# A change to a kernel

A Trainium2 kernel in raw Bass for eight cores. Each change is traced through the code before it is run; then its result is given, and at the end why.

## The inputs

From the reference program:

~~~python
D_MODEL = 1024
BATCH = 8
SEQ = 4096
DEPTH = 2
DEC_BATCH = 8
DEC_SEQ = 32
PAST_LEN = 4096
CHUNK = 64
N_EVEN = (DEPTH + 1) // 2
N_ODD = DEPTH // 2
POOL_GROUPS = 4
POOL_WINDOWS = (2, 4, 8, 16)
POOL_WIDTH = D_MODEL // 2
POOL_GROUP_DIM = POOL_WIDTH // POOL_GROUPS
POOL_HIST = max(POOL_WINDOWS) - 1
ATT_WIDTH = D_MODEL // 2
ATT_HEADS = 8
ATT_HEAD_DIM = ATT_WIDTH // ATT_HEADS
LEFT_CHUNKS = 8
BAND = LEFT_CHUNKS * CHUNK
REL_CLIP = 128
ML_WIDTH = D_MODEL
ML_HEADS = 4
ML_HEAD_DIM = ML_WIDTH // ML_HEADS
EVEN_IN = 2 * POOL_WIDTH + 4 * ATT_WIDTH
ODD_IN = 5 * ML_WIDTH + 2 * ML_HEADS
RMS_EPS = 1e-6
LN_EPS = 1e-6
def setup_inputs(seed: int = 0) -> dict:
    key = jax.random.key(seed)
    ks = jax.random.split(key, 20)
    nrm = jax.random.normal
    f32 = jnp.float32
    cache_rows = min(BAND, PAST_LEN)
    b_i = 0.1 * nrm(ks[16], (N_ODD, ML_HEADS), f32)
    b_f = jnp.linspace(3.0, 6.0, ML_HEADS, dtype=f32)[None, :] + 0.1 * nrm(ks[17], (N_ODD, ML_HEADS), f32)
    return {
        "x_prompt": nrm(ks[0], (BATCH, SEQ, D_MODEL), f32),
        "x_sample": nrm(ks[1], (DEC_BATCH, DEC_SEQ, D_MODEL), f32),
        "cache_pool": nrm(ks[2], (N_EVEN, DEC_BATCH, POOL_HIST, POOL_WIDTH), f32),
        "cache_k": nrm(ks[3], (N_EVEN, DEC_BATCH, cache_rows, ATT_HEADS, ATT_HEAD_DIM), f32),
        "cache_v": nrm(ks[4], (N_EVEN, DEC_BATCH, cache_rows, ATT_HEADS, ATT_HEAD_DIM), f32),
        "state_C": 0.05 * nrm(ks[5], (N_ODD, DEC_BATCH, ML_HEADS, ML_HEAD_DIM, ML_HEAD_DIM), f32),
        "state_n": 0.5 * jnp.abs(nrm(ks[6], (N_ODD, DEC_BATCH, ML_HEADS, ML_HEAD_DIM), f32)),
        "state_m": nrm(ks[7], (N_ODD, DEC_BATCH, ML_HEADS), f32),
        "norm_pre": 1.0 + 0.05 * nrm(ks[8], (DEPTH, D_MODEL), f32),
        "norm_post": 1.0 + 0.05 * nrm(ks[9], (DEPTH, D_MODEL), f32),
        "w_in_even": nrm(ks[10], (N_EVEN, D_MODEL, EVEN_IN), f32) * D_MODEL ** -0.5,
        "w_pool_mix": nrm(ks[11], (N_EVEN, POOL_GROUPS, POOL_GROUP_DIM, POOL_GROUP_DIM), f32) * POOL_GROUP_DIM ** -0.5,
        "pool_scale": 1.0 + 0.1 * nrm(ks[12], (N_EVEN, POOL_WIDTH), f32),
        "rel_bias": 0.5 * nrm(ks[13], (N_EVEN, ATT_HEADS, 2 * REL_CLIP + 1), f32),
        "w_out_even": nrm(ks[14], (N_EVEN, POOL_WIDTH + ATT_WIDTH, D_MODEL), f32) * (POOL_WIDTH + ATT_WIDTH) ** -0.5,
        "w_in_odd": nrm(ks[15], (N_ODD, D_MODEL, ODD_IN), f32) * D_MODEL ** -0.5,
        "b_gate_odd": jnp.concatenate([b_i, b_f], axis=-1),
        "mlstm_norm": 1.0 + 0.05 * nrm(ks[18], (N_ODD, ML_WIDTH), f32),
        "w_out_odd": nrm(ks[19], (N_ODD, ML_WIDTH, D_MODEL), f32) * ML_WIDTH ** -0.5,
    }
~~~

## The kernel

This version passes the check below. Parts that the changes do not touch are left out, as marked.

~~~python
import numpy as np
from contextlib import ExitStack
import concourse.bass as bass
import concourse.mybir as mybir
from concourse.bass_utils import run_bass_kernel_spmd
F32 = mybir.dt.float32
BF16 = mybir.dt.bfloat16
ALU = mybir.AluOpType
AF = mybir.ActivationFunctionType
AX = mybir.AxisListType
D = 1024
T = 4096
NS = 32
NMT = 8
# ... lines 15 to 17 left out
class Sig:
# ... lines 19 to 24 left out
        self.layer = 0
# ... lines 26 to 30 left out
    def tick(self, *key):
        self.n += self.by
        self.marks[self.flat(key)] = self.n
        return self.sem, self.by
    def at(self, *key):
        if "second" not in self.marks:
            return self.sem, 1
        return self.sem, self.marks[self.flat(key)]
    def in_layer(self, layer, *key):
        if "second" not in self.marks:
            return self.sem, 1
        return self.sem, self.marks[(layer,) + self.flat(key)[1:]]
    def now(self):
        return self.sem, self.n
# ... lines 45 to 48 left out
    def wait_ge(self, sem, value):
        if self.met.get(sem.name, 0) < value:
            self.met[sem.name] = value
            self.e.wait_ge(sem, value)
class Banks:
    def __init__(self, marks, ring, layer=0):
        self.marks = marks
        self.layer = layer
        self.size = ring
        self.area = {}
        self.before = {}
# ... lines 60 to 62 left out
        self.before[key] = [self.held[a] for a in areas if a in self.held]
# ... lines 64 to 77 left out
SIGNALS = (
    "pe_hT", "pe_bank", "pe_S", "pe_pv", "pe_attT", "pe_out", "pe_kT", "pe_ro", "pe_upd", "pe_outT",
    "a_sq", "a_h", "a_bank", "a_tanh", "a_exp", "a_e4", "a_post", "a_kT", "a_m", "a_C", "a_hc", "a_ctr",
    "v_const", "v_e4", "v_hT", "v_V", "v_gate", "v_pool", "v_mix", "v_PT", "v_nrm", "v_atk", "v_att", "v_y", "v_res",
    "v_m", "v_wv", "v_S", "v_st", "v_C", "v_out", "v_oT", "v_sg",
# ... lines 83 to 94 stand in the diff
def parts(m, j):
    return [p for p in GROUPS[j] if m or p[0] >= 0]
def groups_of(m):
    return [(hp, j) for hp in range(4) for j in range(5) if parts(m, j)]
def l0_order(banks):
    order = []
    later = []
    def step(*s):
        order.append(s)
# ... lines 104 to 114 left out
        kind = item[0]
# ... lines 116 to 121 left out
        if kind in ("gp", "ga"):
# ... lines 123 to 133 left out
        items = []
# ... lines 135 to 138 left out
        for kind in ("k", "q", "u", "ga", "gp"):
# ... lines 140 to 147 left out
    def spread_pool(m, items):
        at = min(2, len(items))
        items.insert(at, ("call", ("pool", m)))
        for g in range(4):
            at = min(at + (2 if g < 3 else 5), len(items))
            items.insert(at, ("call", ("pooled", m, g)) + ((("hist", m),) if g == 3 and m < NMT - 1 else ()))
    def sample_items():
        items = [("pool_p", NMT - 1, 0), ("s_hT",)] + [("s_feat", kind) for kind in ("q", "k", "u", "ga", "gp")]
        items.append(("call", ("s_cv",)))
# ... lines 157 to 162 stand in the diff
    def round_items(r):
        items = []
        new = in_proj(r + 1) if r + 1 < NMT else []
# ... lines 166 to 183 left out
        if r >= 1:
            first = items.index(("hT", g0 + 3)) + 1 if r + 1 < NMT else 6 if r < NMT else 0
# ... lines 186 to 192 stand in the diff
    for g in (0, 1):
        step("sq", g)
        step("h", g)
# ... lines 196 to 198 left out
    for r in range(-1, NMT):
        items = round_items(r)
# ... lines 201 to 225 left out
            pending.append((r, hp, j))
        while items:
# ... lines 228 to 233 stand in the diff
    step("s_pool")
    for g in range(4):
        step("s_pooled", g)
# ... lines 237 to 240 left out
    items = round_items(NMT)
    for hp in range(4):
# ... lines 243 to 246 left out
        if hp < 3:
            banks.fill(("S", "s", hp + 1, 0), "S")
            step("s_qk", hp + 1)
# ... lines 250 to 255 stand in the diff
    while later:
        passed()
# ... lines 258 to 279 left out
def l1_order(banks):
    order = []
# ... lines 282 to 290 left out
    def put(s):
        kind = s[0]
        if kind in ("hT", "kT", "outT", "ctr", "cin"):
            banks.ring(s)
        elif kind in DENSE and s not in banks.area:
            lead(s)
        elif kind in ("S", "gT"):
            banks.fill(s, "S")
        elif kind == "ro":
            banks.fill(s, "ro")
        elif kind == "upd":
            banks.fill(s, "S" if s[2] % 2 else "upd")
        order.append(s)
        if kind in DENSE:
            passed()
        if kind == "gate":
            for n, name in ((1, "g1"), (2, "g2"), (9, "gT"), (10, "g4")):
                after(n, (name, s[1]))
        elif kind == "k" and s[2] == 1:
            after(1, ("kT", s[1]))
        elif kind == "z":
            after(1, ("zg", s[1], s[2]))
        elif kind == "upd" and s[2] % 2 == 1:
            nxt = pos(s[1]) + 1
            if s[1] != "s" and nxt < len(CHUNKS) and tile_of(CHUNKS[nxt]) == tile_of(s[1]):
                after(1, ("cb", CHUNKS[nxt], s[2] // 2))
        elif kind == "g4" and s[1] != "s" and s[1]:
            for hh in range(4):
                after(1 + hh // 2, ("cb", 4 * s[1], hh))
        elif kind == "out":
            after(1, ("y",) + s[1:])
            if s[2] == 1:
                after(1, ("rms", s[1]))
                after(3, ("res", s[1]))
# ... lines 325 to 327 left out
    def load(n):
        return [("ld", CHUNKS[n])] if n < len(CHUNKS) else []
    def prep(n, what):
        return [(what, CHUNKS[n])] if n < len(CHUNKS) else []
# ... lines 332 to 334 left out
        items = [("k", c, 0), ("k", c, 1), ("o", c, 0)]
# ... lines 336 to 342 left out
    def steps(c, p, pp, items):
# ... lines 344 to 356 left out
        if p is not None:
# ... lines 358 to 371 left out
            out[rest[1]][0].append(("hc", p, 1))
            for k in range(4):
# ... lines 374 to 388 stand in the diff
        items = dense(c, pp)
        at = steps(c, p, pp, items)
        for s in items:
            lead(s)
            for x in at[s][0]:
                put(x)
            put(s)
            for x in at[s][1]:
# ... lines 397 to 404 stand in the diff
            put(("hT", 0))
            order.extend(prep(3, "h") + load(5) + prep(4, "sq"))
            put(("hT", 1))
# ... lines 408 to 446 left out
def build_nc(marks):
    nc = bass.Bass("TRN2", target_bir_lowering=False)
    def din(name, shape):
        return nc.dram_tensor(name, shape, F32, kind="ExternalInput").ap()
    def dout(name, shape):
        return nc.dram_tensor(name, shape, F32, kind="ExternalOutput").ap()
    xp = din("xp", [T, D])
# ... lines 454 to 460 left out
    gpre = din("gpre", [128, 2, 8])
    gpost = din("gpost", [128, 2, D])
# ... lines 463 to 470 left out
    ident = din("ident", [128, 128])
    w1in = din("w1in", [128, 8, 5128])
    w1out = din("w1out", [128, 8, D])
    bgate = din("bgate", [128, 8])
    gmlT = din("gmlT", [128, 8])
    tri = din("tri", [128, 128])
# ... lines 477 to 490 left out
    x1d = nc.dram_tensor("x1d", [T, D], F32, kind="Internal").ap()
    x1sd = nc.dram_tensor("x1sd", [NS, D], F32, kind="Internal").ap()
    with ExitStack() as st:
# ... lines 494 to 502 stand in the diff
            for s in S.values():
                marks[("fence", layer, s.name)] = s.n
                s.layer = layer + 1
        with ExitStack() as st0:
            def sb0(name, shape, dt=F32):
                return st0.enter_context(nc.sbuf_tensor(name, shape, dt))
            def ps0(name, shape, dt=F32):
# ... lines 510 to 525 stand in the diff
            mixedT = sb0("mixedT", [128, 12, 512], BF16)
            ex = sb0("ex", [128, 3, 2, 512], BF16)
            tg = sb0("tg", [128, 2, 512])
            rr = sb0("rr", [128, 512])
            rcp = sb0("rcp", [128, 4, 2])
            atk = sb0("atk", [128, 2, 512], BF16)
# ... lines 532 to 540 stand in the diff
            corr_t = sb0("corr_t", [128, 4, 16])
            twos = sb0("twos", [128, 64], BF16)
            nhalf = sb0("nhalf", [128, 1])
            nb = sb0("nb", [128, 8, 2])
            ms = sb0("ms", [128, 40])
            rs = sb0("rs", [128, 40])
# ... lines 547 to 552 stand in the diff
            uTs = tg[:, 0, 128:320].rearrange("p (g t) -> p g t", g=4)
            qTs = tg[:, 0, 320:384].bitcast(BF16).rearrange("p (g t) -> p g t", g=4)
# ... lines 555 to 573 left out
            gs_all = [(m, hp, j) for m in range(NMT) for hp, j in groups_of(m)]
            ex_slot = {k: n % 3 for n, k in enumerate(gs_all)}
            ex_prev = {k: gs_all[n - 3] if n >= 3 else None for n, k in enumerate(gs_all)}
            def bank(key):
# ... lines 578 to 583 stand in the diff
                if g == 3:
                    return tA[:].rearrange("p a f -> p (a f)")[:, 0:D]
                return xr[:, g % 2, :]
# ... lines 587 to 590 left out
            def pe0(e):
# ... lines 592 to 601 left out
                def feat(key, out, kind, c, rhs):
                    co = W0_COL[kind] + c * 128
# ... lines 604 to 606 left out
                def tok(key, kind, lhs, nt):
                    co = W0_COL[{"kt": "k", "ut": "u"}.get(kind, kind)]
# ... lines 609 to 750 left out
            def act0(e):
# ... lines 752 to 766 left out
                for s in order:
# ... lines 768 to 840 left out
                    elif kind == "kTc":
                        q.wait_ge(*S["pe_hT"].at(s))
                        src = bank(s).bitcast(BF16).rearrange("p (k t) -> p k t", k=8)[:, 0:4, :]
# ... lines 844 to 847 left out
                    elif kind == "s_feat":
                        src = bank(s)[:, 0:4 * NS].rearrange("p (c t) -> p c t", c=4)
# ... lines 850 to 880 left out
            def dve0(e):
# ... lines 882 to 889 left out
                def pooled(m, g, ut, n, first):
                    w = POOLW[g]
                    last = ut[:, g, :]
                    if g < 2:
                        base, lo, k, i = 16 - (w - 1), -(w - 1), 1, 0
                        while k < w:
# ... lines 896 to 901 left out
                            last, base, k, i = tA[:, i % 2, :], 0, 2 * k, i + 1
                        q.wait_ge(*S["v_pool"].now())
                    else:
                        q.wait_ge(*S["g_sum"].at(m, g))
                        last = tB[:, 0 if g == 2 else 1, :]
# ... lines 907 to 935 left out
                    e.tensor_tensor(out=mixedT[:, 4 + hp, 0:NS], in0=pN[:, 0:NS], in1=rrs, op=ALU.mult).then_inc(*S["v_att"].tick("s", hp))
# ... lines 937 to 945 left out
                e.tensor_copy(out=identb[:], in_=identf[:]).then_inc(*S["v_const"].tick("identb"))
# ... lines 947 to 949 left out
                    e.tensor_scalar(out=pscale_t[:], in0=pscale_t[:], scalar1=0.5, scalar2=None, op0=ALU.mult).then_inc(*S["v_const"].tick("pscale"))
# ... lines 951 to 955 left out
                def gate(s):
# ... lines 957 to 969 left out
                def hT_out(key, out, nt, *ev):
                    q.wait_ge(*S["pe_hT"].at(key))
                    src = bank(key).bitcast(BF16).rearrange("p (k t) -> p k t", k=8)[:, :, 0:nt]
# ... lines 973 to 975 left out
                for s in order:
# ... lines 977 to 1013 left out
                    elif kind == "qk":
# ... lines 1015 to 1026 left out
                        e.tensor_tensor(out=x, in0=x, in1=t, op=ALU.mult).then_inc(*S["v_PT"].tick(s[1:]))
                    elif kind == "norm":
                        norm(*s[1:])
                    elif kind == "attT":
# ... lines 1031 to 1033 left out
                            q.wait_ge(*S["pe_out"].at("out", 4 * m - 5, 1))
                        e.tensor_copy(out=mixedT[:, att_chunk(m, hp), :], in_=bank(s).bitcast(BF16)[:, 0:512]).then_inc(*S["v_att"].tick(m, hp))
                        B.emptied(s, S["v_att"], m, hp)
# ... lines 1037 to 1047 stand in the diff
                        y(s[1], s[2], 128 if s[1] != "s" else NS)
                    elif kind == "s_hT":
                        q.wait_ge(*S["v_gate"].now())
                        hT_out(s, hTs[:, :, :], NS, "s")
                    elif kind == "s_feat" and s[1] in ("gp", "ga"):
                        q.wait_ge(*S["a_tanh"].at(s))
                        q.wait_ge(*S["v_nrm"].at("rg", NMT - 2, 3))
                        src = bank(s)[:, 0:4 * NS].rearrange("p (c t) -> p c t", c=4)
                        e.scalar_tensor_tensor(out=gpTs if s[1] == "gp" else gaTs, in0=tgs[:, 0 if s[1] == "gp" else 1, :, :], scalar=1.0, in1=src,
                                               op0=ALU.add, op1=ALU.mult).then_inc(*S["v_gate"].tick(s))
                        B.emptied(s, S["v_gate"], *s)
                    elif kind == "s_tok" and s[1] == "V":
                        q.wait_ge(*S["pe_bank"].at(s))
# ... lines 1061 to 1065 left out
                    elif kind == "s_mix":
                        q.wait_ge(*S["pe_bank"].at(s))
                        q.wait_ge(*S["v_gate"].at("s_feat", "gp"))
                        q.wait_ge(*S["pe_out"].at("out", 4 * NMT - 5, 1))
# ... lines 1070 to 1082 left out
                        e.tensor_tensor(out=x, in0=x, in1=ES[0:NS, h0:h0 + 2, 4, :], op=ALU.mult).then_inc(*S["v_PT"].tick("s", hp))
# ... lines 1084 to 1087 left out
            def pool0(e):
                q = Seq(e)
                def sums(m, g, ut, n):
# ... lines 1091 to 1094 left out
                    last = ut[:, g, :]
# ... lines 1096 to 1100 left out
                    while k < w:
# ... lines 1102 to 1107 left out
                        last, base, k, i = tB[:, i % 2, :], 0, 2 * k, i + 1
# ... lines 1109 to 1127 left out
                for kind in ("V", "k", "q", "u", "ga", "gp"):
                    co = W0_COL[kind]
# ... lines 1130 to 1135 left out
                e.dma_start(out=wmixb[:], in_=wmix).then_inc(*S["d_wmix"].tick(0))
                for s in order:
# ... lines 1138 to 1151 left out
                    elif s[0] == "s_x":
                        q.wait_ge(*S["a_h"].at(4 * NMT - 1))
                        e.dma_start(out=ckb, in_=ck.rearrange("(b p) f -> p b f", p=128)).then_inc(*S["d_ck"].tick(0))
                        rstd("s", NS, 32)
                    elif s[0] == "s_cv":
                        q.wait_ge(*S["pe_pv"].at(NMT - 2, 3, 4))
                        for blk in range(4):
# ... lines 1159 to 1168 stand in the diff
                        sums("s", 3, uTs, NS)
                    elif s[0] == "rms":
                        post("s", NS, 0)
                fence(q, 0)
            def sp0(e):
                q = Seq(e)
                for s in order:
                    kind = s[0]
                    if kind == "ld":
# ... lines 1178 to 1180 left out
                        e.dma_start(out=rows(g), in_=xp[g * 128:(g + 1) * 128, :]).then_inc(*rows_sig(g).tick(g))
                        if g == 0:
                            e.dma_start(out=identf[:], in_=ident).then_inc(*S["d_ident"].tick(0))
                            e.dma_start(out=gpre_t[:], in_=gpre).then_inc(*S["d_gpre"].tick(0))
                    if kind == "V" and s[1] == 0 and s[2] == 0:
                        for dst, src in ((pscale_t[:], pscale), (corr_t[:], corr), (gpost_t[:], gpost[:, 0, :])):
                            e.dma_start(out=dst, in_=src).then_inc(*S["d_const"].tick("all"))
                        e.dma_start(out=nb[:], in_=biasT[:, :, 2, 0:2]).then_inc(*S["d_small"].tick(0))
                        e.dma_start(out=maskf, in_=mask5[:, 0:5:4, :]).then_inc(*S["d_mask"].tick(0))
                        q.wait_ge(*S["d_wV"].at(0))
                        for p in range(2):
                            e.dma_start(out=biasf[:, 4 * p:4 * p + 4, :, :], in_=biasT[:, 4 * p:4 * p + 4, 0:2, :]).then_inc(*S["d_bias"].tick(p))
                    elif kind == "V" and s[1] == NMT - 1:
                        j = s[2]
                        q.wait_ge(*S["a_bank"].at(s))
                        e.dma_start(out=o_v_p[j * 128:(j + 1) * 128, :], in_=ostg[:, 0, :]).then_inc(*S["d_o0"].tick("v", j))
                    elif kind == "kt":
                        j = s[2]
                        q.wait_ge(*S["a_bank"].at(s))
                        e.dma_start(out=o_k_p[j * 128:(j + 1) * 128, :], in_=ostg[:, 1, :]).then_inc(*S["d_o1"].tick("k", j))
                    elif kind == "pool_p":
                        q.wait_ge(*S["a_bank"].at(s))
# ... lines 1203 to 1220 stand in the diff
                        q.wait_ge(*S["pe_bank"].at("pool_p", NMT - 1, 0))
                        e.dma_start(out=tA[0:15, 0, 0:512], in_=cpool).then_inc(*S["d_bias"].tick("cpool"))
                        e.dma_start(out=biasS_sb, in_=biasS.rearrange("p h d q -> p (h d q)")).then_inc(*S["d_bias"].tick("s"))
                    elif kind == "s_tok":
                        which = s[1]
                        q.wait_ge(*S["a_bank"].at(s))
                        if which == "ut":
                            e.dma_start(out=o_pool_s, in_=ostg[17:32, 0, :]).then_inc(*S["d_o0"].tick("pool_s"))
                        elif which == "kt":
                            e.dma_start(out=o_k_s, in_=ostg[0:NS, 1, :]).then_inc(*S["d_o1"].tick("k_s"))
                        else:
                            e.dma_start(out=o_v_s, in_=ostg[0:NS, 0, :]).then_inc(*S["d_o0"].tick("v_s"))
                    elif kind == "res":
                        q.wait_ge(*S["v_res"].at("s"))
                        e.dma_start(out=x1sd, in_=xr[0:NS, 0, :]).then_inc(*S["d_x1s"].tick("out"))
# ... lines 1236 to 1243 left out
        with ExitStack() as st1:
            def sb1(name, shape, dt=F32):
# ... lines 1246 to 1256 stand in the diff
            ktok = sb1("ktok", [128, 3, D], BF16)
            kT = sb1("kT1", [128, 2, 8, 128], BF16)
# ... lines 1259 to 1266 left out
            outm = sb1("outm", [128, D], BF16)
            outT = sb1("outT", [128, 8, 128], BF16)
            xq = sb1("xq1", [128, 2, D])
# ... lines 1270 to 1279 stand in the diff
            mall = sb1("mall", [4, 2, 5])
            Mt = sb1("Mt", [4, 4])
# ... lines 1282 to 1285 left out
            bgc = sb1("bgc", [36, 1])
# ... lines 1287 to 1308 left out
            def sl2(c):
                return pos(c) % 2
# ... lines 1311 to 1318 left out
            def par(r):
                return 1 if r == "s" else r % 2
            def pe1(e):
# ... lines 1322 to 1331 left out
                def project(s, half):
                    kind = s[0]
                    if half == 0:
# ... lines 1335 to 1344 stand in the diff
                            out, lhs, rhs = ring(s)[:, 0:n], W1["q"][:, kc, s[2] * 128:(s[2] + 1) * 128], hT[:, kc, 0:n]
                        elif kind == "gate":
                            n = 4 * 128 if s[1] != "s" else NS
                            out, lhs, rhs = ring(s)[0:36, 0:n], Wg[:, kc, :], hT[:, kc, 0:n]
                        else:
                            nt = rows_of(s[1])
                            t0 = in_tile(s[1]) * 128
                            lhs = outT[:, kc, 0:nt] if kind == "out" else hT[:, kc, t0:t0 + nt]
                            out, rhs = ring(s)[0:nt, :], W1[kind][:, kc, s[2] * 512:(s[2] + 1) * 512]
# ... lines 1354 to 1360 stand in the diff
                        project(s[1], 0)
                    elif kind in ("q", "gate", "k", "v", "o", "z", "out"):
# ... lines 1363 to 1371 left out
                    elif kind == "gT":
# ... lines 1373 to 1382 left out
                        e.matmul(out=pS[:, 32:32 + nj], lhsT=ones4[:, :], rhs=ddg[:].rearrange("p j h -> p (j h)")[:, 0:nj], start=True,
                                 stop=True).then_inc(*S["pe_S"].tick(s))
# ... lines 1385 to 1423 left out
                    elif kind == "cin":
# ... lines 1425 to 1434 left out
                        i.then_inc(*S["pe_bank"].tick(s))
                    elif kind == "ctr":
# ... lines 1437 to 1446 left out
                        i.then_inc(*S["pe_bank"].tick(s))
                fence(q, 1)
            def act1(e):
                q = Seq(e)
                def from_bank(key, out, src, scale=1.0):
                    q.wait_ge(*S["pe_bank"].at(key))
                    e.activation(out=out, in_=src, func=AF.Copy, scale=scale).then_inc(*S["a_bank"].tick(key))
                    B1.emptied(key, S["a_bank"], *key)
                for s in order1:
                    kind = s[0]
# ... lines 1457 to 1463 stand in the diff
                                     accum_out=ms[0:nt, pos(c):pos(c) + 1]).then_inc(*S["a_sq"].tick("l1", c))
                    elif kind == "h":
# ... lines 1466 to 1468 left out
                        if back(c, 2) is not None:
                            q.wait_ge(*S["pe_hT"].at("hT", back(c, 2)))
                        e.activation(out=h[0:nt, sl2(c), :], in_=xr[0:nt, sl2(c), :], func=AF.Copy, scale=rs[0:nt, pos(c):pos(c) + 1]).then_inc(*S["a_h"].tick("l1", c))
# ... lines 1472 to 1543 left out
                    elif kind == "out":
                        c, hf = s[1:]
                        nt = rows_of(c)
                        q.wait_ge(*S["pe_bank"].at(s))
                        q.wait_ge(*S["a_sq"].now())
                        q.wait_ge(*S["a_post"].now())
                        e.activation(out=junk[0:nt, 0:512], in_=ring(s)[0:nt, :], func=AF.Square, scale=1.0 / 32.0,
                                     accum_out=pms[0:nt, sl2(c), hf:hf + 1]).then_inc(*S["a_post"].tick("l1", c, hf))
                    elif kind == "ctr":
                        which, n = s[1:]
                        q.wait_ge(*S["pe_bank"].at(s))
# ... lines 1555 to 1563 left out
            def dve1(e):
                q = Seq(e)
# ... lines 1566 to 1578 stand in the diff
                        t0 = in_tile(c) * 128
                        q.wait_ge(*S["pe_hT"].at(s))
                        scaled_T(s, S["v_hT"], hT[:, :, t0:t0 + nt], nt, gpre_t[:, 1, :], "l1", c)
                    elif kind == "g1":
                        r = s[1]
                        n = 512 if r != "s" else NS
                        q.wait_ge(*S["pe_bank"].at("gate", r))
                        if tile_before(r) is not None:
                            q.wait_ge(*S["pe_S"].at("gT", tile_before(r)))
                        e.tensor_scalar(out=AC[:, 0, 0:n], in0=ring(("gate", r))[32:36, 0:n], scalar1=bgc[32:36, :], scalar2=None,
                                        op0=ALU.add).then_inc(*S["v_m"].tick("ig", r))
# ... lines 1590 to 1717 left out
                    elif kind == "outT":
# ... lines 1719 to 1722 left out
                        if back(c, 1) is not None:
                            q.wait_ge(*S["pe_bank"].at("out", back(c, 1), 1))
# ... lines 1725 to 1734 left out
                    elif kind == "res":
# ... lines 1736 to 1740 left out
                        q.wait_ge(*S["d_xq%d" % sl2(c)].at("l1", c))
                        e.scalar_tensor_tensor(out=x, in0=ysb[0:nt, :], scalar=prs[0:nt, sl2(c), 1:2], in1=x, op0=ALU.mult,
                                               op1=ALU.add).then_inc(*S["v_res"].tick("l1", c))
                    elif kind == "y":
                        c, hf = s[1:]
# ... lines 1746 to 1751 stand in the diff
                                        op=ALU.mult).then_inc(*S["v_y"].tick("l1", c, hf))
                        B1.emptied(key, S["v_y"], "l1", c, hf)
                    elif kind == "cin":
                        n = s[1]
                        q.wait_ge(*S["pe_bank"].at(s))
# ... lines 1757 to 1762 left out
            def pool1(e):
# ... lines 1764 to 1768 left out
                e.dma_start(out=Wg[:, :, 0:4], in_=w1in[:, :, 5124:5128]).then_inc(*S["d_w1g"].tick(0))
                e.dma_start(out=Wg[:, :, 32:36], in_=w1in[:, :, 5120:5124]).then_inc(*S["d_w1g"].tick(1))
                e.memset(mall[:, 0, 0:1], 0.0).then_inc(*S["g_set"].tick("m"))
                for s in order1:
# ... lines 1773 to 1788 left out
                    elif kind == "rms":
# ... lines 1790 to 1794 left out
                        e.tensor_tensor(out=a, in0=pms[0:nt, sl2(c), 0:1], in1=pms[0:nt, sl2(c), 1:2], op=ALU.add).then_inc(*S["g_prs"].tick("sum1", c))
                        q.wait_ge(*S["g_prs"].now())
                        e.tensor_scalar(out=a, in0=a, scalar1=EPS, scalar2=None, op0=ALU.add).then_inc(*S["g_prs"].tick("eps1", c))
                        q.wait_ge(*S["g_prs"].now())
# ... lines 1799 to 1811 stand in the diff
                fence(q, 1)
            def sp1(e):
                q = Seq(e)
                for s in order1:
                    kind = s[0]
                    if kind == "ld":
# ... lines 1818 to 1837 stand in the diff
                        if back(c, 2) is not None:
# ... lines 1839 to 1844 stand in the diff
                        c = s[1]
                        nt = rows_of(c)
                        q.wait_ge(*S["v_res"].at("l1", c))
                        dst = ys if c == "s" else yp[c * 128:(c + 1) * 128, :]
                        e.dma_start(out=dst, in_=xq[0:nt, sl2(c), :]).then_inc(*S["d_y%d" % sl2(c)].tick("l1", c))
                    elif kind == "ctr":
# ... lines 1851 to 1856 left out
                        else:
                            e.dma_start(out=on.rearrange("h (c k) -> (h c) k", c=2), in_=ctr[0:8, 0, 0:128]).then_inc(*S["d_ctr0"].tick(which, n))
                            m_at = mall[:, 1, 1:2] if which == "s" else mall[:, (NMT - 1) % 2, 4:5]
                            q.wait_ge(*S["v_m"].at("m", "s" if which == "s" else NMT - 1))
# ... lines 1861 to 1895 left out
def kernel(x_prompt, x_sample, cache_pool, cache_k, cache_v, state_C, state_n, state_m,
# ... lines 1897 to 1906 left out
    tri = np.triu(np.ones((128, 128), np.float32))
# ... lines 1908 to 1941 left out
~~~

## The check

Each version is built for the chip and then run in the instruction-level simulator with its race detector on. The run must end, and the outputs must be finite and agree with the reference within bounds. A version can fail by a data race, a semaphore race, a deadlock, NaN or inf, wrong values, a read of memory that it has not written, or a refusal by the build. The simulator fills memory that was never written with NaN and refuses most reads of bytes that still belong to an earlier tile.

## Change 1, to the kernel above

~~~diff
--- before.py
+++ after.py
@@ -83,12 +83,13 @@
     "g_set", "g_rs", "g_sum", "g_u", "g_res", "g_prs", "g_ln", "g_zero",
 )
 LOADS = (
-    "d_ident", "d_gpre", "d_const", "d_x0", "d_x1", "d_xq0", "d_xq1", "d_y0", "d_y1", "d_o0", "d_o1", "d_bias", "d_mask", "d_small", "d_wmix",
+    "d_ident", "d_gpre", "d_const", "d_x0", "d_x1", "d_xq0", "d_xq1", "d_xq2", "d_xq3", "d_y0", "d_y1", "d_y2", "d_y3", "d_o0", "d_o1", "d_bias", "d_mask", "d_small", "d_wmix",
     "d_wV", "d_wk", "d_wu", "d_wq", "d_wgp", "d_wga", "d_wout", "d_ck", "d_cv", "d_x1s",
     "d_c1", "d_x10", "d_x11", "d_ctr0", "d_ctr1", "d_n", "d_w1g", "d_w1k", "d_w1o", "d_w1z", "d_w1v", "d_w1q", "d_w1out",
 )
 W0_COL = {"u": 0, "q": 512, "k": 1024, "V": 1536, "gp": 2048, "ga": 2560}
 EARLY_W1 = ("k", "o", "z")
+LATE_W1 = ("q", "v", "out")
 W1_COL = {"q": 0, "k": 1024, "v": 2048, "o": 3072, "z": 4096}
 GROUPS = (((0, 0, 4),), ((-1, 0, 4),), ((-2, 0, 3), (3, 3, 4)), ((-3, 0, 2), (2, 2, 4)), ((-4, 0, 1), (1, 1, 4)))
 TABLED = ((0, 2, 1), None, (2, 4, 0), (1, 4, 0), (0, 3, 0))
@@ -157,6 +158,7 @@
         items += [("s_tok", kind) for kind in ("ut", "kt", "V")]
         items.append(("call", ("early_w1",)))
         items += [("kTc", blk) for blk in range(4)]
+        items.append(("call", ("x1_0",)))
         spread_pool(NMT - 1, items)
         items.insert(items.index(("call", ("pooled", NMT - 1, 3))) + 1, ("call", ("s_ld",)))
         return items
@@ -186,7 +188,12 @@
             last = items.index(("mix", r, 0)) if r < NMT else 0
             for j in range(3, -1, -1):
                 g = 4 * (r - 1) + j
-                items[first + (last - first) * j // 4:first + (last - first) * j // 4] = [("call", ("xq", g)), ("out", g, 0), ("out", g, 1)]
+                loads = (("xq", g),)
+                if r == NMT - 1:
+                    loads = tuple(("xq", x) for x in range(g, g + 4)) if j == 0 else (("xq", g + 1),) if j == 3 else ()
+                elif r == NMT:
+                    loads = tuple(("xq", x) for x in range(g + 1, g + 4)) if j == 0 else ()
+                items[first + (last - first) * j // 4:first + (last - first) * j // 4] = [("call",) + loads, ("out", g, 0), ("out", g, 1)]
         return items
     for g in range(4):
         step("ld", g)
@@ -228,6 +235,7 @@
             take()
     while pending:
         pv(banks, order, later, *pending.pop(0))
+    step("late_w1", "q")
     step("s_es")
     banks.ring(("s_cpool",))
     step("s_cpool")
@@ -250,6 +258,7 @@
         if hp == 1:
             banks.ring(("s_mix",))
             step("s_mix")
+    step("late_w1", "v")
     for hf in range(2):
         banks.ring(("out", "s", hf))
         order.append(("out", "s", hf))
@@ -374,15 +383,10 @@
                 i, h = spots[k * len(spots) // 4]
                 out[i][h].append(("upd", p, 4 + k))
         return out
-    for n in (0, 1):
-        order.extend(load(n))
-    for n in (0, 1):
-        order.extend(prep(n, "sq") + prep(n, "h"))
-    order.extend(load(2))
+    order.extend(prep(0, "sq") + prep(0, "h") + load(2))
     order.append(("in_s",))
-    for i in range(5):
-        put(("cin", i))
     put(("hT", "s"))
+    order.extend(prep(1, "sq") + prep(1, "h"))
     prev = [None, None]
     for c in CHUNKS:
         p, pp = prev
@@ -397,8 +401,12 @@
                 put(x)
             if c == "s" and s == ("k", c, 0):
                 order.extend(prep(2, "sq") + prep(2, "h") + load(3) + load(4))
+                order.append(("consts",))
             if c == "s" and s == ("o", c, 0):
                 order.extend(prep(3, "sq"))
+            if s == ("q", "s", 1):
+                for i in range(5):
+                    put(("cin", i))
         if c == "s":
             for hh in range(4):
                 order.append(("cb", "s", hh))
@@ -494,9 +502,16 @@
         S = {n: Sig(nc, st, n, marks) for n in SIGNALS}
         S.update({n: Sig(nc, st, n, marks, 16) for n in LOADS})
         WA = st.enter_context(nc.sbuf_tensor("WA", [128, 24576], BF16))
+        WB = st.enter_context(nc.sbuf_tensor("WB", [128, 24672], BF16))
+        xr = st.enter_context(nc.sbuf_tensor("xr", [128, 2, D], F32))
+        identf = st.enter_context(nc.sbuf_tensor("identf", [128, 128], F32))
+        identb = st.enter_context(nc.sbuf_tensor("identb", [128, 128], BF16))
+        gpre_t = st.enter_context(nc.sbuf_tensor("gpre_t", [128, 2, 8], F32))
+        W1 = {kind: WA[:, n * 8192:(n + 1) * 8192].rearrange("p (k f) -> p k f", k=8) for n, kind in enumerate(EARLY_W1)}
+        W1.update({kind: WB[:, n * 8192:(n + 1) * 8192].rearrange("p (k f) -> p k f", k=8) for n, kind in enumerate(LATE_W1)})
         def fence(q, layer):
             for s in S.values():
-                if layer == 0 and s.name in ["d_w1" + kind for kind in EARLY_W1]:
+                if layer == 0 and s.name in ["d_x1s"] + ["d_w1" + kind for kind in EARLY_W1 + LATE_W1]:
                     continue
                 q.wait_ge(s.sem, marks.get(("fence", layer, s.name), 0))
         def close(layer):
@@ -510,16 +525,15 @@
                 return st0.enter_context(nc.psum_tensor(name, shape, dt))
             W0 = WA[:].rearrange("p (k f) -> p k f", k=8)
             W0out = sb0("W0out", [128, 8, D], BF16)
-            E4 = sb0("E4", [128, 8, 4, 128], BF16)
-            kR = sb0("kR", [128, 4, 12, 128], BF16)
-            Vr = sb0("Vr", [128, 12, 8, 65], BF16)
-            qT = sb0("qT", [128, 2, 4, 512], BF16)
-            xr = sb0("xr", [128, 2, D])
+            E4 = WB[:, 0:4096].rearrange("p (h d q) -> p h d q", h=8, d=4)
+            qT = WB[:, 4096:8192].rearrange("p (m c t) -> p m c t", m=2, c=4)
+            kR = WB[:, 8192:14336].rearrange("p (c b t) -> p c b t", c=4, b=12)
+            Vr = WB[:, 14336:20576].rearrange("p (b h d) -> p b h d", b=12, h=8)
+            gaK = WB[:, 20576:24672].rearrange("p (m c t) -> p m c t", m=2, c=4)
             h = sb0("h", [128, 2, D], BF16)
             hT = sb0("hT", [128, 8, 512], BF16)
             uT = sb0("uT", [128, 4, 528])
             gpT = sb0("gpT", [128, 4, 512], BF16)
-            gaK = sb0("gaK", [128, 2, 4, 512], BF16)
             pooledT = sb0("pooledT", [128, 4, 512], BF16)
             tA = sb0("tA", [128, 2, 528])
             tB = sb0("tB", [128, 2, 528])
@@ -532,9 +546,6 @@
             ysb = sb0("ysb", [128, D])
             xq = sb0("xq", [128, 2, D])
             junk = sb0("junk", [128, D], BF16)
-            identf = sb0("identf", [128, 128])
-            identb = sb0("identb", [128, 128], BF16)
-            gpre_t = sb0("gpre_t", [128, 2, 8])
             gpost_t = sb0("gpost_t", [128, D])
             wmixb = sb0("wmixb", [128, 4, 128], BF16)
             pscale_t = sb0("pscale_t", [128, 4])
@@ -547,6 +558,7 @@
             pms = sb0("pms", [128, 2, 2])
             prs = sb0("prs", [128, 2, 2])
             ostg = sb0("ostg", [128, 2, 512])
+            xqx = hT[:].rearrange("p k t -> p (k t)").bitcast(F32).rearrange("p (a f) -> p a f", a=2)
             biasf = xq[:].rearrange("p a (h d q) -> p (a h) d q", d=2, q=128)
             maskf = ysb[:, 0:256].rearrange("p (d q) -> p d q", d=2)
             hTs = tg[:, 0, 0:128].bitcast(BF16).rearrange("p (k t) -> p k t", k=8)
@@ -578,6 +590,10 @@
                 return pD[:, B.area[key][0], :]
             def att_chunk(m, hp):
                 return 4 + 4 * (m % 2) + hp
+            def res_at(g):
+                return g % 2 if g < 4 * NMT - 8 else g % 4
+            def res_rows(g):
+                return xq[:, res_at(g), :] if res_at(g) < 2 else xqx[:, res_at(g) - 2, :]
             def rows(g):
                 if g == 2:
                     return ostg[:].rearrange("p a f -> p (a f)")
@@ -1037,11 +1053,11 @@
                     elif kind == "res":
                         g = s[1]
                         nt, par = (128, g % 2) if g != "s" else (NS, 0)
-                        x = xq[:, par, :] if g != "s" else xr[0:NS, 0, :]
+                        x = res_rows(g) if g != "s" else xr[0:NS, 0, :]
                         q.wait_ge(*S["g_prs"].at(g))
                         q.wait_ge(*S["v_y"].at(g, 1))
                         if g != "s":
-                            q.wait_ge(*S["d_xq%d" % par].at(g))
+                            q.wait_ge(*S["d_xq%d" % res_at(g)].at(g))
                         e.scalar_tensor_tensor(out=x, in0=ysb[0:nt, :], scalar=prs[0:nt, par, 1:2], in1=x, op0=ALU.mult,
                                                op1=ALU.add).then_inc(*S["v_res"].tick(g))
                     elif kind == "y":
@@ -1159,10 +1175,18 @@
                             e.dma_start(out=Vr[:, 8 + blk, :, 0:64], in_=cv[blk * 128:(blk + 1) * 128, :].rearrange("p (h d) -> p h d", d=64)).then_inc(*S["d_cv"].tick(0))
                     elif s[0] == "early_w1":
                         q.wait_ge(*S["pe_bank"].at("s_tok", "V"))
-                        for n, kind in enumerate(EARLY_W1):
-                            co = W1_COL[kind]
-                            e.dma_start(out=WA[:, n * 8192:(n + 1) * 8192].rearrange("p (k f) -> p k f", k=8),
-                                        in_=w1in[:, :, co:co + 1024]).then_inc(*S["d_w1" + kind].tick(0))
+                        for kind in EARLY_W1:
+                            e.dma_start(out=W1[kind], in_=w1in[:, :, W1_COL[kind]:W1_COL[kind] + D]).then_inc(*S["d_w1" + kind].tick(0))
+                    elif s == ("late_w1", "q"):
+                        q.wait_ge(*S["pe_S"].at(gs_all[-1]))
+                        q.wait_ge(*S["v_PT"].at(gs_all[-1]))
+                        e.dma_start(out=W1["q"], in_=w1in[:, :, W1_COL["q"]:W1_COL["q"] + D]).then_inc(*S["d_w1q"].tick(0))
+                    elif s == ("late_w1", "v"):
+                        q.wait_ge(*S["pe_pv"].at("s", 3))
+                        q.wait_ge(*S["v_att"].at("s", 3))
+                        q.wait_ge(*S["v_mix"].at("s"))
+                        e.dma_start(out=W1["v"], in_=w1in[:, :, W1_COL["v"]:W1_COL["v"] + D]).then_inc(*S["d_w1v"].tick(0))
+                        e.dma_start(out=W1["out"], in_=w1out).then_inc(*S["d_w1out"].tick(0))
                     elif s[0] == "s_pool":
                         sums("s", 2, uTs, NS)
                     elif s == ("s_pooled", 2):
@@ -1203,18 +1227,24 @@
                         e.dma_start(out=o_pool_p, in_=ostg[0:15, 0, :]).then_inc(*S["d_o0"].tick("pool_p"))
                     elif kind == "xq":
                         g = s[1]
-                        if g >= 2:
-                            q.wait_ge(*S["d_y%d" % (g % 2)].at(g - 2))
+                        if g < 2:
+                            q.wait_ge(*S["a_e4"].at(7))
+                        elif g in (4 * NMT - 6, 4 * NMT - 5):
+                            q.wait_ge(*S["pe_bank"].at("gp", NMT - 1, 3))
                         else:
-                            q.wait_ge(*S["a_e4"].at(7))
-                        e.dma_start(out=xq[:, g % 2, :], in_=xp[g * 128:(g + 1) * 128, :]).then_inc(*S["d_xq%d" % (g % 2)].tick(g))
+                            q.wait_ge(*S["d_y%d" % res_at(g)].at(g - 2 if g < 4 * NMT - 4 else g - 4))
+                        e.dma_start(out=res_rows(g), in_=xp[g * 128:(g + 1) * 128, :]).then_inc(*S["d_xq%d" % res_at(g)].tick(g))
                     elif kind == "res" and s[1] != "s":
                         g = s[1]
                         q.wait_ge(*S["v_res"].at(g))
-                        e.dma_start(out=x1d[g * 128:(g + 1) * 128, :], in_=xq[:, g % 2, :]).then_inc(*S["d_y%d" % (g % 2)].tick(g))
+                        e.dma_start(out=x1d[g * 128:(g + 1) * 128, :], in_=res_rows(g)).then_inc(*S["d_y%d" % res_at(g)].tick(g))
                     elif kind == "s_x":
                         q.wait_ge(*S["a_h"].at(4 * NMT - 2))
                         e.dma_start(out=xr[0:NS, 0, :], in_=xs).then_inc(*S["d_x0"].tick("s"))
+                    elif kind == "x1_0":
+                        q.wait_ge(*S["pe_hT"].at("kTc", 3))
+                        q.wait_ge(*S["d_y0"].at(0))
+                        e.dma_start(out=xr[:, 1, :], in_=x1d[0:128, :]).then_inc(*S["d_x11"].tick(0))
                     elif kind == "s_ld":
                         q.wait_ge(*S["v_pool"].at(NMT - 1, 3))
                         q.wait_ge(*S["g_sum"].at(NMT - 1, 3))
@@ -1246,11 +1276,7 @@
                 return st1.enter_context(nc.sbuf_tensor(name, shape, dt))
             def ps1(name, shape, dt=F32):
                 return st1.enter_context(nc.psum_tensor(name, shape, dt))
-            W1 = {kind: WA[:, n * 8192:(n + 1) * 8192].rearrange("p (k f) -> p k f", k=8) for n, kind in enumerate(EARLY_W1)}
-            W1late = sb1("W1late", [128, 3, 8, D], BF16)
-            W1.update({kind: W1late[:, n, :, :] for n, kind in enumerate(("q", "v", "out"))})
             Wg = sb1("Wg", [128, 8, 36], BF16)
-            xr = sb1("xr1", [128, 2, D])
             h = sb1("h1", [128, 2, D], BF16)
             hT = sb1("hT1", [128, 8, 512], BF16)
             qT = sb1("qT1", [128, 8, 512], BF16)
@@ -1270,10 +1296,7 @@
             ysb = sb1("ysb1", [128, D])
             junk = sb1("junk1", [128, D], BF16)
             gpost_t = sb1("gpost1_t", [128, D])
-            identf = sb1("identf1", [128, 128])
-            identb = sb1("identb1", [128, 128], BF16)
             tri_t = sb1("tri_t", [128, 128])
-            gpre_t = sb1("gpre1_t", [128, 2, 8])
             gml_t = sb1("gml_t", [128, 8])
             AC = sb1("AC", [4, 2, 512])
             Bt = sb1("Bt", [4, 512])
@@ -1335,10 +1358,10 @@
                         need_free(s)
                         if kind == "out":
                             q.wait_ge(*S["v_oT"].at(s[1]))
-                            q.wait_ge(*S["d_w1out"].at(0))
+                            q.wait_ge(*S["d_w1out"].in_layer(0, 0))
                         else:
                             q.wait_ge(*S["v_hT"].at("l1", tile_chunks(s[1])[-1] if kind in ("q", "gate") else s[1]))
-                            q.wait_ge(*(S["d_w1g"].at(1) if kind == "gate" else S["d_w1" + kind].in_layer(0, 0) if kind in EARLY_W1 else S["d_w1" + kind].at(0)))
+                            q.wait_ge(*(S["d_w1g"].at(1) if kind == "gate" else S["d_w1" + kind].in_layer(0, 0)))
                     for kc in range(4 * half, 4 * half + 4):
                         if kind == "q":
                             n = 4 * 128 if s[1] != "s" else NS
@@ -1354,7 +1377,6 @@
                         i = e.matmul(out=out, lhsT=lhs, rhs=rhs, start=kc == 0, stop=kc == 7)
                     if half == 1:
                         i.then_inc(*S["pe_bank"].tick(s))
-                q.wait_ge(*S["v_const"].at("identb1"))
                 for s in order1:
                     kind = s[0]
                     if kind == "lead":
@@ -1457,7 +1479,8 @@
                     if kind == "sq":
                         c = s[1]
                         nt = rows_of(c)
-                        q.wait_ge(*S["d_x1%d" % sl2(c)].at(c))
+                        if c not in ("s", 0):
+                            q.wait_ge(*S["d_x1%d" % sl2(c)].at(c))
                         q.wait_ge(*S["a_sq"].now())
                         q.wait_ge(*S["a_post"].now())
                         e.activation(out=junk[0:nt, :], in_=xr[0:nt, sl2(c), :], func=AF.Square, scale=1.0 / 32.0,
@@ -1566,13 +1589,12 @@
                 def scaled_T(key, sig, out, nt, gain, *ev):
                     e.tensor_tensor(out=out, in0=ring8(key, nt), in1=gain.unsqueeze(2).to_broadcast([128, 8, nt]), op=ALU.mult).then_inc(*sig.tick(*ev))
                     B1.emptied(key, sig, *ev)
-                q.wait_ge(*S["d_c1"].at("ident"))
-                e.tensor_copy(out=identb[:], in_=identf[:]).then_inc(*S["v_const"].tick("identb1"))
-                q.wait_ge(*S["d_c1"].at("consts"))
-                e.tensor_scalar(out=bgc[0:4, :], in0=bgc[0:4, :], scalar1=-1.0, scalar2=None, op0=ALU.mult).then_inc(*S["v_const"].tick("nbf"))
-                e.tensor_scalar(out=gml_t[:], in0=gml_t[:], scalar1=0.25, scalar2=None, op0=ALU.mult).then_inc(*S["v_const"].tick("gml"))
                 for s in order1:
                     kind = s[0]
+                    if kind == "consts":
+                        q.wait_ge(*S["d_c1"].at("consts"))
+                        e.tensor_scalar(out=bgc[0:4, :], in0=bgc[0:4, :], scalar1=-1.0, scalar2=None, op0=ALU.mult).then_inc(*S["v_const"].tick("nbf"))
+                        e.tensor_scalar(out=gml_t[:], in0=gml_t[:], scalar1=0.25, scalar2=None, op0=ALU.mult).then_inc(*S["v_const"].tick("gml"))
                     if kind == "hT":
                         c = s[1]
                         nt = rows_of(c)
@@ -1746,6 +1768,7 @@
                         nt = rows_of(c)
                         key = ("out", c, hf)
                         q.wait_ge(*S["a_post"].at("l1", c, hf))
+                        q.wait_ge(*S["d_const"].at("gpost"))
                         if back(c, 1) is not None:
                             q.wait_ge(*S["v_res"].at("l1", back(c, 1)))
                         e.tensor_tensor(out=ysb[0:nt, hf * 512:(hf + 1) * 512], in0=ring(key)[0:nt, :], in1=gpost_t[0:nt, hf * 512:(hf + 1) * 512],
@@ -1799,13 +1822,6 @@
                         if back(c, 2) is not None:
                             q.wait_ge(*S["v_res"].at("l1", back(c, 2)))
                         e.tensor_tensor(out=b, in0=a, in1=nhalf[0:nt, :], op=ALU.pow).then_inc(*S["g_prs"].tick("l1", c))
-                    elif kind == "in_s":
-                        q.wait_ge(*S["d_ctr0"].at("in"))
-                        q.wait_ge(*S["d_x10"].at("s"))
-                        q.wait_ge(*S["d_x11"].at(0))
-                        for kind in ("q", "v"):
-                            e.dma_start(out=W1[kind], in_=w1in[:, :, W1_COL[kind]:W1_COL[kind] + D]).then_inc(*S["d_w1" + kind].tick(0))
-                        e.dma_start(out=W1["out"], in_=w1out).then_inc(*S["d_w1out"].tick(0))
                     elif kind == "zero":
                         q.wait_ge(*S["pe_bank"].at("ctr", "s", 4))
                         e.memset(Cf[:], 0.0).then_inc(*S["g_zero"].tick(0))
@@ -1818,20 +1834,18 @@
                         c = s[1]
                         if back(c, 2) is not None:
                             q.wait_ge(*S["a_h"].at("l1", back(c, 2)))
-                        src, nt = (x1sd, NS) if c == "s" else (x1d[c * 128:(c + 1) * 128, :], 128)
-                        e.dma_start(out=xr[0:nt, sl2(c), :], in_=src).then_inc(*S["d_x1%d" % sl2(c)].tick(c))
-                        if c == 0:
-                            e.dma_start(out=identf[:], in_=ident).then_inc(*S["d_c1"].tick("ident"))
-                            q.wait_ge(*S["d_c1"].now())
-                            for n, (dst, src) in enumerate(((gpre_t[:], gpre), (gpost_t[:], gpost[:, 1, :]), (tri_t[:], tri), (gml_t[:], gmlT),
-                                                            (bgc[0:4, :], bgate[0:1, 4:8].rearrange("a k -> k a")),
-                                                            (bgc[32:36, :], bgate[0:1, 0:4].rearrange("a k -> k a")))):
-                                e.dma_start(out=dst, in_=src).then_inc(*S["d_c1"].tick("consts"))
+                        if c == 1:
+                            q.wait_ge(*S["d_x1s"].in_layer(0, "out"))
+                        e.dma_start(out=xr[:, sl2(c), :], in_=x1d[c * 128:(c + 1) * 128, :]).then_inc(*S["d_x1%d" % sl2(c)].tick(c))
                     elif kind == "in_s":
+                        for dst, src in ((bgc[0:4, :], bgate[0:1, 4:8].rearrange("a k -> k a")), (bgc[32:36, :], bgate[0:1, 0:4].rearrange("a k -> k a")),
+                                         (gml_t[:], gmlT), (tri_t[:], tri)):
+                            e.dma_start(out=dst, in_=src).then_inc(*S["d_c1"].tick("consts"))
                         for hh in range(4):
                             e.dma_start(out=sCf[:, 2 * hh:2 * hh + 2, :], in_=sC[hh].rearrange("(vb p) k -> p vb k", p=128)).then_inc(*S["d_ctr0"].tick("in"))
                         e.dma_start(out=snf, in_=sn.rearrange("h (c k) -> (h c) k", c=2)).then_inc(*S["d_ctr0"].tick("in"))
                         e.dma_start(out=mall[:, 1, 0:1], in_=sm).then_inc(*S["d_n"].tick("sm"))
+                        e.dma_start(out=gpost_t[:], in_=gpost[:, 1, :]).then_inc(*S["d_const"].tick("gpost"))
                     elif kind == "xq":
                         c = s[1]
                         nt = rows_of(c)
@@ -1839,6 +1853,8 @@
                             q.wait_ge(*S["d_y%d" % sl2(c)].at("l1", back(c, 2)))
                         else:
                             q.wait_ge(*S["pe_bank"].at("cin", 4))
+                        if c == "s":
+                            q.wait_ge(*S["d_x1s"].in_layer(0, "out"))
                         src = x1sd if c == "s" else x1d[c * 128:(c + 1) * 128, :]
                         e.dma_start(out=xq[0:nt, sl2(c), :], in_=src).then_inc(*S["d_xq%d" % sl2(c)].tick("l1", c))
                     elif kind == "res":
~~~

### Trace

1. Hunks, in order.
- LOADS gains d_xq2/3 and d_y2/3; LATE_W1 is added.
- l0_order gains ("x1_0",), ("late_w1","q") and ("late_w1","v"), and regroups the "xq" calls of rounds 7 and 8.
- l1_order drops load(0) and load(1), moves prep(1) after hT "s", adds "consts", and moves the five "cin" after ("q","s",1).
- WB, xr, identf, identb and gpre_t become outer tensors; E4, qT, kR, Vr and gaK become views of WB. The layer 0 fence skips d_x1s and all d_w1 weights.
- xqx views hT as two fp32 rows; res_at and res_rows choose among four slots.
- Pool issues the late weights, SP issues x1_0, and the layer 1 loads and waits are rewritten.

2. Views of WB. E4 = 8·4·128 = 4096, qT = 2·4·512 = 4096, kR = 4·12·128 = 6144, Vr = 12·8·65 = 6240, gaK = 4096. The sum is 24672, equal to WB, and the slices 0, 4096, 8192, 14336, 20576 abut. W1 q takes 0:8192, v 8192:16384, out 16384:24576. Layer 0 exchanges tensors for views of equal size; layer 1 grows by (24672−24576)·2 = 192 bytes. Growth is small, and the whole total cannot be formed from the printed lines.

3. Does weight q overwrite live data? It covers exactly E4 and qT. Pool waits `S["pe_S"].at(gs_all[-1])`, the score step (7,3,4) that last reads qT, and `S["v_PT"].at(gs_all[-1])`, the last multiply by an E4 table. TABLED[4] is (0, 3, 0), and that step does tick v_PT. The sample uses qTs in tg and multiplies by ES. ES is defined in omitted lines; nothing printed places it in E4.

4. Do v and out overwrite live data? They cover kR, Vr and all but the last 96 elements of gaK. Pool waits pe_pv("s",3), after which no V read remains; the score matmuls that read kR are earlier on PE, whose matmuls complete in program order by the Trainium skill's TensorE page. gaK feeds the prompt's gating, whose result passes through PE before v_att; the sample's v_att("s",3) is later on VectorE, which is a strict FIFO. The step stands after the hp loop, and ("out","s",hf) follows it and needs those mixedT rows, so the producers precede it in the common order. No cycle is visible.

5. Four residual slots. For g < 24, res_at is g%2. Then 24→0, 25→1, 26→2, 27→3, 28→0, up to 31→3. Round 7 (g 24..27) loads 24 to 27 before out 24, nothing at j=1 or 2, and 28 before out 27. Round 8 loads 29, 30, 31 before out 28. Each g is loaded once.
Waits: 24 on d_y0(22), 25 on d_y1(23), 26 and 27 on pe_bank("gp",7,3), 28 on d_y0(24), 31 on d_y3(27). Load 28 sits just before out 27, three output groups after out 24; load 31 sits a round after out 27. In both cases the "res" store should already be in the list; the helper that delays it is omitted.

6. xqx lives in hT: 4096 bf16 are 2048 fp32, two rows of 1024. Is hT still read after ("gp",7,3)? The step ("pool_p",7,0), the first sample item, reads `uT` and not hT; ("gp",7,3) is the last projection of tile 7, so the wait on gp covers PE's reads of hT. In round 7 `first` is 6, so the xq call follows pool_p in the list. SP handles pool_p with `q.wait_ge(*S["a_bank"].at(s))` before that call, and ACT filled its staging from the PE result. That earlier SP wait also orders PE's reads of hT before the DMA, and the V and kt steps likewise. VectorE's "res" reads the same `res_rows(g)` under `d_xq%d` of res_at, and the store uses the matching d_y, so names and rows agree.

7. x1_0 writes xr[:,1,:]. Its last prompt occupant is g=31. ckb is loaded after a_h(31) and is 4·512 bf16, one xr row's size. x1_0 waits pe_hT("kTc",3), so the transposes of ckb are finished, and d_y0(0), so x1d rows 0..127 have landed. The item follows the four kTc items. SP itself issued the store of g=0 long before.

8. Layer 1 reads of xr. CHUNKS starts "s", 0, so slots are 0 and 1. `if c not in ("s", 0)` drops the d_x1 waits. Chunk 0 was ticked on d_x11 in layer 0, which the fence still waits. "s" is VectorE's v_res("s") result, also fenced. The skipped d_x1s store only reads xr slot 0: reading beside it is harmless, and the first overwrite, chunk 1, waits `S["d_x1s"].in_layer(0, "out")` and a_h of "s". The layer 1 read of x1sd, xq "s", has the same wait. Later slot 0 loads follow chunk 1 on SP.

9. Removed waits. Pool's in_s block lost waits on d_ctr0, d_x10 and d_x11; those only delayed weight loads that no longer happen there. identb1 is gone because identb is written in layer 0 and kept; identf and gpre_t too, and gpre was loaded whole, so `gpre_t[:, 1, :]` exists. Weights are awaited through in_layer(0, 0) for q, k, v, o, z and out; gate keeps d_w1g. PE's own d_ctr0 wait for cin is in omitted lines.

10. Constants. Four DMAs tick d_c1 under "consts", and `at` returns the last mark, 64, so the wait means all four. "consts" enters the list when ("k","s",0) is put; the printed start of items has k first, so VectorE sees it before g1 reads bgc. Does gpost_t have a wait now? `q.wait_ge(*S["d_const"].at("gpost"))` is added in y, its only printed reader; that tick is alone on d_const in layer 1 after the fenced 48.

11. Moved cin. SP's xq for "s" or chunk 0 waits pe_bank("cin",4). The xq of "s" belongs to later output work, since in the first iteration p is None. in_s, which loads sCf, is before hT "s". The cb "s" steps are appended after the item loop, hence after cin. Chunk 1's load waits a_h("s"), whose sq and h precede it and need nothing from SP. No cycle appears.

12. Weighing: the riskiest new access is xqx over hT, closed by the gp wait; next is the skipped d_x1s fence, closed by the waits at chunk 1 and xq "s". Residual doubt lies in omitted aliases (ES, gaTs) and in the list positions of delayed res steps. The forecast is that the version passes.

Verdict before the run: it passes the check (chance of passing: 77 in 100).

### Result

The version passed the check. It also gave the right result on a Trainium2 chip.

## Why change 1 passed

A near version failed with a data race:

~~~text
RaceCondition: Single-core race (core 0)
WRITE(xr) without proper synchronization with prior op READ(xr) that updates s_d_x1s to 16, but this WRITE only waited on s_d_x1s >= 0. Both are SDMA packets (numbered per (queue, engine) ring, over the whole run, in the order their producers registered them): prior is packets on HWDGE queue of SP (qSPDynamicHW) engines 0,1,2,3,4,5,6,7,8,9,10,11,12,13,14,15 (#121 on engine 0); current is packets on HWDGE queue of SP (qSPDynamicHW) engines 0,1,2,3,4,5,6,7,8,9,10,11,12,13,14,15 (#122 on engine 0): the two DMAs spray these bytes over their engines differently (or the simulator does not know which [cut]
[cut]
~~~

From that version to this one:

~~~diff
--- before.py
+++ after.py
@@ -405,5 +405,5 @@
             if c == "s" and s == ("o", c, 0):
                 order.extend(prep(3, "sq"))
-            if c == "s" and s == ("z", c, 1):
+            if s == ("q", "s", 1):
                 for i in range(5):
                     put(("cin", i))
@@ -1769,5 +1769,5 @@
                         key = ("out", c, hf)
                         q.wait_ge(*S["a_post"].at("l1", c, hf))
-                        q.wait_ge(*S["d_c1"].at("gpost"))
+                        q.wait_ge(*S["d_const"].at("gpost"))
                         if back(c, 1) is not None:
                             q.wait_ge(*S["v_res"].at("l1", back(c, 1)))
@@ -1835,4 +1835,6 @@
                         if back(c, 2) is not None:
                             q.wait_ge(*S["a_h"].at("l1", back(c, 2)))
+                        if c == 1:
+                            q.wait_ge(*S["d_x1s"].in_layer(0, "out"))
                         e.dma_start(out=xr[:, sl2(c), :], in_=x1d[c * 128:(c + 1) * 128, :]).then_inc(*S["d_x1%d" % sl2(c)].tick(c))
                     elif kind == "in_s":
@@ -1844,5 +1846,5 @@
                         e.dma_start(out=snf, in_=sn.rearrange("h (c k) -> (h c) k", c=2)).then_inc(*S["d_ctr0"].tick("in"))
                         e.dma_start(out=mall[:, 1, 0:1], in_=sm).then_inc(*S["d_n"].tick("sm"))
-                        e.dma_start(out=gpost_t[:], in_=gpost[:, 1, :]).then_inc(*S["d_c1"].tick("gpost"))
+                        e.dma_start(out=gpost_t[:], in_=gpost[:, 1, :]).then_inc(*S["d_const"].tick("gpost"))
                     elif kind == "xq":
                         c = s[1]
~~~

The place that could most easily have broken is slot 0 of `xr`. It is now one tensor for both layers, and the layer 0 fence skips `d_x1s`. SP's last layer 0 DMA there is `e.dma_start(out=x1sd, in_=xr[0:NS, 0, :])`, which raises `d_x1s` to 16. In layer 1, `load(2)` loads chunk 1 into slot 0, because "s" is position 0 and chunk 1 is position 2.

The line that keeps it right is `if c == 1: q.wait_ge(*S["d_x1s"].in_layer(0, "out"))`. The near version lacks it; the other lines that differ move the "cin" steps and count the `gpost` load on `d_const`, and they touch neither `xr` nor `d_x1s`. Its message names a WRITE(xr) that waited on `s_d_x1s >= 0` against a READ(xr) that updates it to 16, as packets #121 and #122 on SP's queue. That fits this store and this load, which would follow it in SP's list; the printed part of the message names no source line.

The `a_h` wait on "s" covers only ScalarE's reads, not the DMA's read. The Trainium skill's DMA page says that nothing orders DMAs across the 16 engines, and the message objects that these two DMAs spray the bytes over their engines differently, or in a way the simulator does not know. So here the full semaphore count is what shows that the store has finished reading. Before this change the fence waited for `d_x1s`, because it skipped only the early weights, and layer 1 had its own `xr1`.

The trace in hindsight. Step 1's "all d_w1 weights" is too wide: the fence does not skip `d_w1g`, which the printed code raises only in layer 1. Step 8 decided it: it found that the fence skips `d_x1s`, that chunk 1 makes the first overwrite of slot 0, and that the added wait closes it. Step 12 ranked this second, behind the `xqx` view over `hT`.

Several closings rest on left-out lines: where ES lies (step 3), the path of `gaK` (step 4), the delay of "res" (step 5), round 7's item list (step 6) and where `ckb` lies (step 7). The simulator pass and the correct chip result settle these for the outcome, without showing which unseen line does so.

To carry over. When a buffer becomes shared across two phases and the fence between them drops a DMA's semaphore, find the first later write to the bytes that DMA reads and check that it waits for the full count. An earlier place on the same DMA queue is no substitute where the two DMAs may move the same bytes on different engines.
